# A change to a kernel

A Trainium2 kernel in raw Bass. Each change is traced through the code before it is run; then its result is given, and at the end why.

## The inputs

From the reference program:

~~~python
D_MODEL = 1024
BATCH = 1
SEQ = 256
DEPTH = 1
D_MIX = D_MODEL
HEAD_DIM = 64
NSA_HEADS = 8
NSA_KV_HEADS = 2
NSA_WIDTH = NSA_HEADS * HEAD_DIM
KV_W = NSA_KV_HEADS * HEAD_DIM
CONV_GROUPS = 8
CONV_WIDTH = D_MIX - NSA_WIDTH
CONV_K = 3
CMP_BLK = 32
CMP_STRIDE = 16
SEL_BLK = 64
SEL_TOPN = 8
WINDOW = 512
Q_BLK = 64
FORCE_SCORE = 1e4
REL_BUCKETS = 32
REL_MAX_DIST = 128
PEER_HEADS = 8
PEER_NKEYS = 128
PEER_EXPERTS = PEER_NKEYS * PEER_NKEYS
PEER_QDIM = 128
PEER_TOPK = 16
PEER_CHUNK = 128
EPS = 1e-6
IN_SIZES = (NSA_WIDTH, KV_W, KV_W, KV_W, KV_W, KV_W, KV_W, NSA_HEADS * 3,
            CONV_WIDTH, CONV_WIDTH, CONV_WIDTH)
IN_COLS = sum(IN_SIZES)
SPLIT_POINTS = tuple(int(v) for v in np.cumsum(IN_SIZES)[:-1])
ATT_HEADS = 8
ATT_HEAD_DIM = 128
ATT_WIDTH = ATT_HEADS * ATT_HEAD_DIM
MOBA_BLOCK = 256
MOBA_TOPK = 3
Q_CHUNK = 128
ROPE_THETA = 500000.0
ROPE_DIM = ATT_HEAD_DIM // 4
GDN_HEADS = 8
GDN_KDIM = 128
GDN_VDIM = 128
GDN_KWIDTH = GDN_HEADS * GDN_KDIM
def setup_inputs(seed=0):
    out = dict(first_inputs(seed))
    for name, value in second_inputs(seed + 1).items():
        if name != "x":
            out[name + "_2"] = value
    return out
def setup_inputs(seed=0):
    import zlib
    import numpy as np
    out = dict(_drawn_inputs(seed))
    spreads = {}
    factors = {'ln_ffn_g': 2.837, 'cmp_pe_k': 8.0, 'norm_attn_g': 3.153, 'norm_conv_g': 3.226}
    for name, (base, spread) in spreads.items():
        noise = np.random.default_rng([zlib.crc32(name.encode()), seed]).standard_normal(out[name].shape)
        drawn = base * np.exp(spread * noise) if base else spread * noise
        out[name] = __import__('jax').numpy.asarray(drawn.astype(out[name].dtype))
    for name, factor in factors.items():
        out[name] = (out[name] * factor).astype(out[name].dtype)
    return out
~~~

## The kernel

This version passes the check below. Parts that the changes do not touch are left out, as marked.

~~~python
import itertools
import math
from contextlib import ExitStack
import numpy as np
import concourse.bass as bass
from concourse import mybir
F32 = mybir.dt.float32
U32 = mybir.dt.uint32
ALU = mybir.AluOpType
ACT = mybir.ActivationFunctionType
AX = mybir.AxisListType.X
MUL, ADD, SUB, MAX, MIN = ALU.mult, ALU.add, ALU.subtract, ALU.max, ALU.min
P, D, S = 128, 1024, 256
# ... lines 14 to 18 left out
K_ID, K_ONE, K_UT, K_LV, K_NEG = 0, 128, 256, 384, 384 + 7 * 128
# ... lines 20 to 26 left out
V_C, V_BMOD, V_LNM, V_LNF, V_NA, V_NC, V_CW = 0, 8, 56, 64, 72, 76, 80
# ... lines 28 to 58 left out
        for after, f, args, kw, tok, inc in self.items:
# ... lines 60 to 70 left out
        self.t, self.free = t, []
# ... lines 72 to 74 left out
    def take(self):
        for _ in self.banks:
            b = self.banks[self.n % len(self.banks)]
            self.n += 1
            if b.free is not None:
                b.old, b.free = b.free, None
                return b
        raise AssertionError("no bank is free")
def build(nc, x, cst, oh, pc, cmpw, keysT, rel, rows, ab, w_mod, w_in, w_out, wq, puv,
          w_in2, wba, wbb, wo2, out, scr):
    ctx = ExitStack()
    with ctx:
# ... lines 87 to 92 left out
        PE, V, A, G, SP = (Queue(sem(n)) for n in ("s_pe", "s_dve", "s_act", "s_pool", "s_sp"))
        ps = Banks([Bank(ctx.enter_context(nc.psum_tensor(f"ps{i}", [P, 512], F32))) for i in range(8)])
        mm, tr = nc.tensor.matmul, nc.tensor.transpose
        act, cpv = nc.scalar.activation, nc.vector.tensor_copy
        tt_, ts_, stt = nc.vector.tensor_tensor, nc.vector.tensor_scalar, nc.vector.scalar_tensor_tensor
        ttr, red, rec = nc.vector.tensor_tensor_reduce, nc.vector.tensor_reduce, nc.vector.reciprocal
        K = sb("K", [P, K_END])
        PV = sb("PV", [P, V_END])
        X = sb("X", [P, 2, D])
        hT = sb("hT", [P, 8, S])
        tok2 = sb("tok2", [P, 2, D])
        acc = sb("acc", [P, 2, D])
        rowb = sb("rowb", [P, 4, D])
        abb = sb("abb", [P, 16])
        W = sb("W", [P, NSLOT, 8, 512])
        AR = sb("AR", [P, NGB * D])
        st = sb("st", [P, 64])
        modc = sb("modc", [P, 40])
        ident = K[:, K_ID:K_ID + P]
        ones = K[:, K_ONE:K_ONE + P]
        UT = K[:, K_UT:K_UT + P]
        eps = K[:, K_EPS:K_EPS + 1]
        at = [0]
        def ar(n):
            a = AR[:, at[0]:at[0] + n]
            at[0] += n
            assert at[0] <= NGB * D, at[0]
            return a
        plan = []
        for n in (0, 1, 2, 3):
# ... lines 123 to 131 stand in the diff
        for a in (4096, 5120, 4608, 5632, 6144, 6656):
            plan.append((w_in2, a, 512))
        plan += [(w_in2, 3072, 512), (w_in2, 3584, 512)]
        plan += [(w_in2, 8208, 512), (wba, 0, 512), (w_in2, 8720, 512), (wba, 512, 512)]
        plan += [(w_in2, 7168, 512), (w_in2, 7680, 512)]
        plan += [(w_in2, 9232, 512), (wbb, 0, 512), (w_in2, 9744, 512), (wbb, 512, 512)]
        plan += [(wo2, 0, 512), (wo2, 512, 512)]
        wsem = [dsem(f"s_w{i}") for i in range(NSLOT)]
        landed = {}
        def load_w(i, after=()):
            if i < len(plan):
                src, a, n = plan[i]
                for k in (0, 4):
                    landed[i] = SP.dma(nc.sync.dma_start, wsem[i % NSLOT], W[:, i % NSLOT, k:k + 4, 0:n],
                                       src[:, 8 * a + k * n:8 * a + (k + 4) * n].rearrange("p (k n) -> p k n", k=4), after=after)
        turn = [0]
        def next_w():
            i = turn[0]
            turn[0] += 1
            return i, W[:, i % NSLOT], landed[i]
        def done_w(i, tok):
            load_w(i + NSLOT, [tok])
        s_in = dsem("s_in")
        s_in2 = dsem("s_in2")
        s_in3 = dsem("s_in3")
        s_row = dsem("s_row")
        s_rows = [dsem(f"s_row{r}") for r in range(4)]
        mixT = sb("mixT", [P, 8, S])
        t_pc = A.dma(nc.scalar.dma_start, s_in, PV[:, :], pc)
# ... lines 161 to 192 left out
        R_LNF, R_POST, R_G1, R_G2 = (rowb[:, r, :] for r in range(4))
        RT = sb("RT", [P, 6 * 256])
        t_neg = V(nc.vector.memset, PT[32:33, 1, 0:8], NEG)
        b = ps.take()
        t = PE(mm, b.t[0:8, 0:383], tab, oh_sb, start=True, stop=True, after=b.old + [t_oh, t_neg])
# ... lines 198 to 200 left out
        b.free = [t]
# ... lines 202 to 204 left out
        def flip_bias():
            for q in range(4):
                b = ps.take()
                t = PE(mm, b.t[:, :], K[:, K_FLIP:K_FLIP + P], mixT[:, 2 * q:2 * q + 2, :].rearrange("p h j -> p (h j)"),
# ... lines 209 to 212 left out
        cs = st[:, 0:8]
        t_cs = A(act, cs, PV[:, V_C:V_C + 8], ACT.Silu, after=[t_pc])
        def mod_halves(b):
            parts = []
            def columns(n, buf, e, t):
                for j in range(4):
                    lhsT, one, t1 = ((buf[0:1, j * 128:j * 128 + 128], ones[0:1, 0:1], e) if j < 2 else
                                     (buf[:, j * 128:j * 128 + 128], ones[:, 0:1], t))
                    t2 = PE(mm, b.t[:, 4 * n + j:4 * n + j + 1], lhsT, one, start=True, stop=True, after=b.old + [t1, t_in])
                return t2
            for n in range(4):
                buf = hT[:, 2 * n:2 * n + 2, :].rearrange("p k t -> p (k t)")
                i, w, t_w = next_w()
                r = ps.take()
                for k in range(8):
                    tp = PE(mm, r.t[0:1, 0:256], cs[:, k:k + 1], w[:, k, 0:256], start=(k == 0), stop=(k == 7),
                            after=r.old + [t_w, t_cs])
                t = V(ts_, buf[:, 256:512], w[:, 0, 256:512], cs[:, 0:1], None, MUL, after=[t_w, t_cs])
                for k in range(1, 8):
                    t = V(stt, buf[:, 256:512], w[:, k, 256:512], cs[:, k:k + 1], buf[:, 256:512], MUL, ADD, after=[t])
                e = A(act, buf[0:1, 0:256], r.t[0:1, 0:256], ACT.Copy, after=[tp])
# ... lines 234 to 239 left out
        def mod_sum(buf, free):
            i, w, t_w = next_w()
            gtt = nc.gpsimd.tensor_tensor
            t = G(gtt, w[:, :, :], w[:, :, :], cs.unsqueeze(2).to_broadcast([P, 8, 512]), MUL, after=[t_w, t_cs])
            t = G(gtt, w[:, 0:4, :], w[:, 0:4, :], w[:, 4:8, :], ADD, after=[t])
            t = G(gtt, w[:, 0:2, :], w[:, 0:2, :], w[:, 2:4, :], ADD, after=[t])
            t = G(gtt, buf, w[:, 0, :], w[:, 1, :], ADD, after=[t] + free)
            done_w(i, t)
            return t
        def mod_cols_sum(b, c, buf, t):
            for j in range(4):
                t2 = PE(mm, b.t[:, c + j:c + j + 1], buf[:, j * 128:j * 128 + 128], ones[:, 0:1], start=True, stop=True,
                        after=b.old + [t, t_in])
            return t2
        def mod_row_mm(buf, t):
            b = ps.take()
            return b, PE(mm, b.t[:, :], ones, buf, start=True, stop=True, after=b.old + [t, t_in])
        def mod_row_add(r, n, b, t):
            o = rowb[:, r, n * 512:n * 512 + 512]
            b.free = [V(tt_, o, b.t[:, :], o, ADD, after=[t, t_rows[r]])]
            return b.free[0]
        def mod_row(r, n):
            i, w, t_w = next_w()
            b = ps.take()
            for k in range(8):
                t = PE(mm, b.t[:, :], cs[:, k:k + 1].to_broadcast([P, P]), w[:, k, :],
                       start=(k == 0), stop=(k == 7), after=b.old + [t_w, t_cs])
            done_w(i, t)
# ... lines 268 to 287 stand in the diff
            b.free = [t1]
            t2 = V(stt, sc, sc, 1.0, PV[:, g:g + 8], ADD, MUL, after=[t1])
            return sh, sc, t2
        def rms(src, n, dst, after):
            t = V(ttr, junk[:, 0:n], src, src, 1.0 / n, EPS, MUL, ADD, dst, after=after)
            t = A(act, dst, dst, ACT.Sqrt, after=[t])
            return V(rec, dst, dst, after=[t])
        def norm_x(a, rst, after_x, buf, after_buf):
            t = rms(X[:, a, :], D, rst, after_x)
            return V(ts_, buf[:, a, :], X[:, a, :], rst, None, MUL, after=[t] + after_buf)
        def tok_at(a, k):
            return tok2[:, a, k * P:k * P + P]
        def norm_T(tiles, buf, t_buf, sc, sh, after_s, both=True):
            done = []
            lo, n = tiles[0] * P, len(tiles) * P
            for k2 in range(4):
                b = ps.take()
                for kk in range(2):
                    for m, a in enumerate(tiles):
                        k = 2 * k2 + kk
                        t = PE(tr, b.t[:, kk * 256 + m * 128:kk * 256 + m * 128 + 128],
                               buf(a, k), ident, after=b.old + [t_buf[m], t_in])
                for kk in range(2):
                    k = 2 * k2 + kk
                    src, dst = b.t[:, kk * 256:kk * 256 + n], hT[:, k, lo:lo + n]
                    if both and k2 % 2 == 0:
                        if sh is None:
# ... lines 315 to 317 left out
                    elif sh is None:
                        e = A(act, dst, src, ACT.Copy, scale=sc[:, k:k + 1], after=[t] + after_s)
                    else:
                        e = A(act, dst, src, ACT.Identity, scale=sc[:, k:k + 1], bias=sh[:, k:k + 1], after=[t] + after_s)
                    done.append(e)
                b.free = [e]
            return done, t
        t_xb = [norm_x(a, st[:, 8 + a:9 + a], [t_x], tok2, []) for a in range(2)]
        b = ps.take()
        t = mod_halves(b)
        skew = bass.AP(tensor=scr.tensor, offset=0, ap=[[1, P], [384, 8], [1, 256]])
        t_sk = SP.dma(nc.sync.dma_start, s_sk, mixT[:, :, :], skew, after=[t_scr])
        for g in range(2):
            for c in (0, 2144):
                t_cw = SP.dma(nc.sync.dma_start, s_cw, cw[g * 64:g * 64 + 64, c:c + 2144], cmpw[:, c:c + 2144])
        sh1, sc1, t_m1 = mod_affine(b, t, 0, V_LNM, 0)
        t_h, t_xn = norm_T((0, 1), tok_at, t_xb, sc1, sh1, [t_m1])
        def of_k(t_r, k):
            return t_r[k:k + 1] if len(t_r) == 8 else t_r
        def feat(w, cols, rhs, t_w, t_r, b, o, m=P):
            for k in range(8):
                t = PE(mm, b.t[0:m, o:o + S], cols(w, k), rhs[:, k, :], start=(k == 0), stop=(k == 7),
                       after=b.old + [t_w] + of_k(t_r, k))
            return t
        def col(c, n=P):
            return lambda w, k: w[:, k, c:c + n]
        def token(w, c, n, rhs, a, t_w, t_r, b, o):
            for k in range(8):
                t = PE(mm, b.t[:, o:o + n], rhs[:, k, a * 128:a * 128 + 128], w[:, k, c:c + n],
# ... lines 347 to 353 stand in the diff
        i, w, t_w = next_w()
        t_q = []
        for j2 in range(2):
            b = ps.take()
            for jj in range(2):
                t = feat(w, col((2 * j2 + jj) * 128), hT, t_w, t_h, b, jj * 256)
            e = A(act, qT[:, 2 * j2:2 * j2 + 2, :], b.t[:, :].rearrange("p (j t) -> p j t", j=2), ACT.Copy, scale=0.125,
                  after=[t])
            b.free = [e]
            t_q.append(e)
        done_w(i, t)
        mod_next()
        i, w, t_w = next_w()
        t_blk = [[], []]
        for v in range(2):
            b = ps.take()
            t = feat(w, col(v * 128), hT, t_w, t_h, b, 0)
            src = b.t[:, 0:256].rearrange("p (n q) -> p q n", q=16)
            for u in range(2):
                pe = cw[:, v * 32 + u * 16:v * 32 + u * 16 + 16].unsqueeze(2).to_broadcast([P, 16, 15])
                t_blk[v].append(V(tt_, blk[:, v, u * 16:u * 16 + 16, :], src[:, :, u:u + 15], pe, ADD, after=[t, t_cw]))
            b.free = t_blk[v][-1:]
        b = ps.take()
        t = feat(w, col(256), hT, t_w, t_h, b, 0)
        t_ks = A(act, ksT, b.t[:, 0:256], ACT.Copy, after=[t])
        b.free = [t_ks]
        b = ps.take()
        for a in range(2):
            t = token(w, 384, 128, hT, a, t_w, t_h, b, 256 + a * 128)
        t_vs = A(act, vtok[:, :, 0, :], b.t[:, 256:512].rearrange("p (a d) -> p a d", a=2), ACT.Copy, after=[t])
        b.free = [t_vs]
        done_w(i, t)
        mod_next()
        t_B = flip_bias()
        i, w, t_w = next_w()
        b = ps.take()
        t = feat(w, col(0), hT, t_w, t_h, b, 0)
        t_kw = A(act, kwT, b.t[:, 0:256], ACT.Copy, after=[t])
        b.free = [t_kw]
        b = ps.take()
        for a in range(2):
            t = token(w, 128, 152, hT, a, t_w, t_h, b, a * 256)
        done_w(i, t)
        mod_next()
        src = b.t[:, :].rearrange("p (a d) -> p a d", a=2)
        t_vw = A(act, vtok[:, :, 1, :], src[:, :, 0:128], ACT.Copy, after=[t])
        t_gt = A(act, gts, src[:, :, 128:152], ACT.Sigmoid, after=[t])
        b.free = [t_gt]
        t_rows = {}
        def load_row(r, after):
            t_rows[r] = SP.dma(nc.sync.dma_start, s_rows[r], rowb[:, r, :], rows[r, :].partition_broadcast(P), after=after)
        load_row(2, [])
# ... lines 406 to 416 left out
        def compress(v):
            b = ps.take()
            for q in range(32):
                for g in range(2):
                    r = slice(g * 64, g * 64 + 64)
                    t = PE(mm, b.t[r, 0:15], cw[r, 64 + v * 2048 + q * 64:64 + v * 2048 + q * 64 + 64], blk[r, v, q, :],
# ... lines 423 to 426 left out
        def compress_k():
            b = ps.take()
            for g in range(2):
                r = slice(g * 64, g * 64 + 64)
                t = PE(mm, b.t[r, 0:15], cw[r, 64 + 4096:64 + 4160], zcmp[r, 0, 0:15], start=True, stop=True,
# ... lines 432 to 434 left out
        def compress_v():
            bs = [ps.take(), ps.take()]
            for g in range(2):
                r = slice(g * 64, g * 64 + 64)
                t = PE(mm, bs[g].t[0:15, 0:64], zcmp[r, 1, 0:15], cw[r, 64 + 4160:64 + 4224], start=True, stop=True,
# ... lines 440 to 446 left out
        Pb0, Pb1 = [tok2[:, n, :] for n in range(2)], [R_POST, R_LNF]
# ... lines 448 to 455 left out
        def cmp_s1(a):
            n = 7 if a == 0 else 15
            bs = [ps.take(), ps.take()]
            for h in range(8):
                g, j = h // 4, h % 4
                t = PE(mm, bs[g].t[:, j * 16:j * 16 + n], qT[g * 64:g * 64 + 64, j, a * 128:a * 128 + 128],
                       kcT[g * 64:g * 64 + 64, 0:n], start=True, stop=True, after=bs[g].old + t_q + [t_c["k"]])
            t_c["s", a] = bs, t
        def cmp_s2(a):
# ... lines 465 to 475 left out
            t = V(tt_, pcv, pcv, mx.unsqueeze(2).to_broadcast([P, 8, n]), SUB, after=[t])
            t_c["e", a] = A(act, pcv, pcv, ACT.Exp, after=[t])
        def cmp_s3(a):
# ... lines 479 to 486 left out
            t_c["p", a] = V(tt_, pcv, pcv, sm.unsqueeze(2).to_broadcast([P, 8, n]), MUL, after=[t])
        def add_o(a, g, lhsT, rhs, after, last):
            t = PE(mm, O[a].t[g * 64:g * 64 + 64, :], lhsT, rhs, start=not o_open[a][g], stop=last,
# ... lines 490 to 492 left out
        def cmp_turn(a, g):
            n = 7 if a == 0 else 15
            b = ps.take()
            for j in range(4):
                t = PE(tr, b.t[0:n, j * 128:j * 128 + 128], Pc[:, a, 4 * g + j, 0:n], ident, after=b.old + [t_c["p", a]])
            e = A(act, pcT[0:n, g, :], b.t[0:n, :], ACT.Copy, after=[t] + t_c.get(("o", g), []))
# ... lines 499 to 508 left out
        def scores_mm(u):
# ... lines 510 to 514 left out
            for j0 in range(0, 4, per):
                b = ps.take()
                for j in range(j0, j0 + per):
                    t = PE(mm, b.t[:, (j - j0) * nk:(j - j0) * nk + nk], qT[g * 64:g * 64 + 64, j, a * 128:a * 128 + 128],
# ... lines 519 to 536 left out
        def weigh(u):
# ... lines 538 to 542 left out
            stage[u, "e"] = V(tt_, pu_, pu_, sm2[:, u, 4:8].unsqueeze(2).to_broadcast([P, 4, nk]), MUL, after=[t])
        def turn_p(u):
# ... lines 545 to 549 left out
            for kt in range(a + 1):
                b = ps.take()
                for j in range(4):
                    t = PE(tr, b.t[:, j * 128:j * 128 + 128], pu_[:, j, kt * 128:kt * 128 + 128], ident,
                           after=b.old + [stage[u, "e"]])
                e = A(act, PT[:, u % 2, kt * 512:kt * 512 + 512], b.t[:, :], ACT.Copy, after=[t] + old)
# ... lines 556 to 568 left out
        def conv_step(j, a):
            c0, c = a * P, slice(a * P, a * P + P)
            wc = [PV[:, V_CW + r * 4 + j:V_CW + r * 4 + j + 1] for r in range(3)]
# ... lines 572 to 581 left out
        for n, dst in enumerate((cbT, ccT, None)):
            i, w, t_w = next_w()
            for j2 in range(2):
                b = ps.take()
                for jj in range(2):
                    t = feat(w, col((2 * j2 + jj) * 128), hT, t_w, t_h, b, jj * 256)
                src = b.t[:, :].rearrange("p (j t) -> p j t", j=2)
                if dst is not None:
                    e = A(act, dst[:, 2 * j2:2 * j2 + 2, :], src, ACT.Copy, after=[t])
# ... lines 591 to 595 left out
                if j2 == 1:
                    done_w(i, t)
                    mod_next()
# ... lines 599 to 605 left out
        def norm_root(key, n, src, after):
            b = ps.take()
            for j in range(4):
                t = PE(mm, b.t[:, 0:P], ones, src[:, j, :], start=(j == 0), stop=(j == 3), after=b.old + after)
# ... lines 610 to 612 left out
        def conv_mix(a):
            c = slice(a * P, a * P + P)
            n = nrm[:, a, :]
            e = V(rec, n, n, after=[t_cn["c", a]])
            for j in range(4):
                t_mk[a][4 + j] = V(stt, mixT[:, 4 + j, c], oc[:, j, c], PV[:, V_NC + j:V_NC + j + 1], n, MUL, MUL,
                                   after=[e, t_oc[a][j], t_B])
                t_mix[a].append(t_mk[a][4 + j])
        osqs = (osq0, osq0)
        rats = (nrm[:, 2, :], junk[:, 512:640])
        t_os = {}
        def attn_root(a):
            t = A(act, osqs[a], O[a].t[:, :].rearrange("p (j t) -> p j t", j=4), ACT.Square,
                  after=[stage[3 + 4 * a, "O"], stage[1 + 4 * a, "O"]] + t_c["o", 0] + t_c["o", 1] + t_jx[-1:]
                  + ([t_n[0]] if a else []))
            t_os[a] = t
            norm_root(("a", a), rats[a], osqs[a], [t])
        def attn_mix(a, free=[]):
            e = V(rec, rats[a], rats[a], after=[t_cn["a", a]])
            for j in range(4):
                t = V(stt, mixT[:, j, a * P:a * P + P], O[a].t[:, j * P:j * P + P], PV[:, V_NA + j:V_NA + j + 1],
                      rats[a], MUL, MUL, after=[e, t_os[a], t_B] + free)
                t_mk[a][j] = t
                t_mix[a].append(t)
            O[a].free = [t]
        t_mix, t_mk = [[], []], [{}, {}]
        t_mc, t_g1 = [], []
# ... lines 640 to 647 stand in the diff
        qp = mixT
        t_jx = []
        o_banks = {}
        def attn_mm(a, n, k0=0, k1=8):
            i, w, t_w = w_o[n]
            if k0 == 0:
                o_banks[a, n] = ps.take(), None
            b = o_banks[a, n][0]
            for k in range(k0, k1):
                t = PE(mm, b.t[:, :], mixT[:, k, a * P:a * P + P], w[:, k, :], start=(k == 0), stop=(k == 7),
                       after=b.old + [t_w, t_mk[a][k]])
            if k1 == 8 and a == 1:
                done_w(i, t)
            o_banks[a, n] = b, t
            t_mixfree[a] = t
        def attn_add(a, n):
            b, t = o_banks[a, n]
            o = junk[:, n * 512:n * 512 + 512]
            xs = X[:, a, n * 512:n * 512 + 512]
            e = V(tt_, o, b.t[:, :], R_G1[:, n * 512:n * 512 + 512], MUL, after=[t] + t_g1 + t_jx[-1:] + [t_cn["a", a]])
            b.free = [e]
            t_x1[a].append(V(tt_, xs, xs, o, ADD, after=[e]))
            t_jx.append(t_x1[a][-1])
        t_hx = {}
        q_bank = {}
        t_keyfree = []
# ... lines 674 to 682 left out
        def q_norm2(a, free):
# ... lines 684 to 687 left out
            t_hx[a], t_hx[a, "x"] = norm_T((a,), xnb[a], [t], sc2, sh2, [t_m2] + free, both=(a == 0))
        def q_project(a, m, js=(0, 1)):
            c = slice(a * 128, a * 128 + 128)
            i, w, t_w = w_q[m // 2]
# ... lines 692 to 694 left out
            for j in js:
                q = 2 * (m % 2) + j
                for k in range(8):
                    t = PE(mm, b.t[:, j * 128:j * 128 + 128], w[:, k, q * 128:q * 128 + 128], hT[:, k, c],
                           start=(k == 0), stop=(k == 7), after=b.old + [t_w, t_hx[a][k]])
            if js[-1] == 0:
                return
            e = A(act, qp[:, 2 * m:2 * m + 2, c], b.t[:, 0:256].rearrange("p (j t) -> p j t", j=2), ACT.Copy,
# ... lines 703 to 705 left out
            if a == 1 and m % 2:
                done_w(i, t)
        H2 = ([tok2[:, g, :] for g in range(2)],
              [mixT[:, 4 * g:4 * g + 4, :].rearrange("p k t -> p (k t)") for g in range(2)])
        def q_back(a, g, k4, free):
            c = a * 128 + g * 64
            b = ps.take()
            for kk in range(4):
                for q in range(2):
                    t = PE(mm, b.t[q * 64:q * 64 + 64, kk * 128:kk * 128 + 128], hT[:, 4 * k4 + kk, c:c + 64], ident,
                           start=True, stop=True, after=b.old + t_hx[a])
            e = A(act, H2[a][g][:, k4 * 512:k4 * 512 + 512], b.t[:, :], ACT.Copy, after=[t] + free)
            b.free = [e]
            t_h2[a].append(e)
        def key_scores(a, m):
            bs = [ps.take(), ps.take()]
            for p_ in range(2):
                for q in range(2):
                    h = 2 * m + q
                    t = PE(mm, bs[p_].t[:, q * 128:q * 128 + 128],
# ... lines 726 to 730 left out
        v16, ifl, iu = (RT[:, n * 256:n * 256 + 256].rearrange("p (h c s) -> p h c s", h=8, c=2) for n in range(3))
        iu = iu.bitcast(U32)
        cab, i12 = (RT[:, n * 256:n * 256 + 256].rearrange("p (c s) -> p c s", c=2) for n in (3, 4))
        t16, ci = RT[:, 1280:1408], RT[:, 1408:1536].bitcast(U32)
        sw = R_G2.rearrange("p (q k) -> p q k", q=4)
# ... lines 736 to 745 left out
        t_idx, t_gw = {}, {}
        t_eq = {}
        def spread(src, nh, after):
            b = ps.take()
            for q in range(2):
                for g in range(2):
                    t = PE(mm, b.t[q * 64:q * 64 + 64, g * 8 * nh:g * 8 * nh + 8 * nh], ident[:, g * 64:g * 64 + 64],
                           src.rearrange("p (m q) -> p q m", q=2)[:, q, :], start=True, stop=True, after=b.old + after)
            return b, t
        def route(a, hold):
# ... lines 756 to 758 left out
            def pieces(h0, nh, t_f, t_e):
# ... lines 760 to 767 left out
                for h in range(h0, h0 + nh):
                    t_idx[a, h] = t_new
                t = V(red, hr, g3, AX, ADD, after=[t_e])
                t = V(rec, hr, hr, after=[t])
                t = V(tt_, g3, g3, hr.unsqueeze(2).to_broadcast([P, nh, 16]), MUL, after=[t])
# ... lines 773 to 777 left out
                for h in range(h0, h0 + nh):
                    t_gw[a, h] = t
# ... lines 780 to 788 left out
            for h0, nh in groups:
# ... lines 790 to 823 left out
                for u in range(nh):
                    h = h0 + u
                    c0.append(V(tt_, cand[u].rearrange("p (i j) -> p i j", i=16),
                                v16[:, h, 0, :].unsqueeze(2).to_broadcast([P, 16, 16]),
                                v16[:, h, 1, :].unsqueeze(1).to_broadcast([P, 16, 16]), ADD, after=t_sel))
# ... lines 829 to 841 left out
                t_x = V(tt_, g3, t163[:, hs, :], t163[:, hs, 0:1].to_broadcast([P, nh, 16]), SUB, after=c3)
# ... lines 843 to 865 left out
                for c in range(2):
                    src = cab[:, c, cs_].rearrange("p (h s) -> p h s", h=nh)
                    t = V(tt_, eq, src.unsqueeze(3).to_broadcast([P, nh, 16, 16]),
                          i16.unsqueeze(1).unsqueeze(1).to_broadcast([P, nh, 16, 16]), ALU.is_equal, after=[t] + t_eq.get("hold", []))
                    yield
                    t = V(tt_, eq, eq, ifl[:, hs, c, :].unsqueeze(2).to_broadcast([P, nh, 16, 16]), MUL, after=[t])
# ... lines 872 to 882 left out
            for _ in range(3):
                for _ in range(5):
                    yield
                flush(1)
        def advance(gen, n):
            for _ in range(n):
                for _ in gen:
                    break
        qp = mixT
        conv_step(2, 0)
        conv_step(3, 0)
        turn_p(3)
        pv_(2)
        pv_(3)
        attn_root(0)
        norm_root(("c", 0), nrm[:, 0, :], cbT[:, :, 0:P], t_oc[0])
        rb = [mod_row_mm(*t_ms[4 + n]) for n in range(2)]
        attn_mix(0)
        conv_mix(0)
        for n in range(2):
            t_g1.append(mod_row_add(2, n, *rb[n]))
        attn_mm(0, 0)
        for j in range(4):
            conv_step(j, 1)
        attn_add(0, 0)
        attn_mm(0, 1)
# ... lines 909 to 925 stand in the diff
                q_back(0, g, k4, [t_hx[0, "x"]] if g == 0 else [stage[3, "T"]])
        q_project(0, 1)
        while (0, 0) not in t_idx or (0, 0) not in t_gw:
            advance(routes[0], 1)
        ring = [[n, [t_gel[0], t_gel[1], t_c["k"], t_c["v"]] + (t_mix[1] + [t_mixfree[0]] if n > 2 else [])] for n in range(5)]
        late_t = {}
        def half1():
            yield [lambda: weigh(4), lambda: scores_mm(5)]
            yield [lambda: scores_add(5), lambda: turn_p(4)]
            yield [lambda: weigh(5), lambda: pv_(4), lambda: scores_mm(6)]
            yield [lambda: scores_add(6), lambda: turn_p(5)]
            yield [lambda: weigh(6), lambda: pv_(5), lambda: q_project(0, 2)]
            yield [lambda: turn_p(6), lambda: cmp_s1(1)]
            t_keys[1] = SP.dma(nc.sync.dma_start, s_k, kT_sb[1], keys3, after=[stage[6, "T"]])
            yield [lambda: cmp_s2(1), lambda: pv_(6), lambda: scores_mm(7)]
            yield [lambda: cmp_s3(1), lambda: scores_add(7), lambda: q_project(0, 3)]
            yield [lambda: weigh(7), lambda: cmp_turn(1, 0), lambda: cmp_turn(1, 1)]
            late_t["dg"] = stage[7, "e"]
            t_dgs = [t for f in dg_free for t in f]
            t_eq["hold"] = [late_t["dg"]]
            eqbuf[0] = acc[:, 1, :].rearrange("p (h s j) -> p h s j", h=4, s=16)
            yield [lambda: turn_p(7)]
            load_row(0, [stage[7, "T"]])
            yield [lambda: pv_(7), lambda: cmp_add(1, 0), lambda: cmp_add(1, 1)]
            late_t["six"] = [stage[7, "e"]] + t_c["o", 0] + t_c["o", 1]
            ring.append([5, [stage[7, "O"]]])
# ... lines 952 to 969 left out
        def fetch(a, c):
            while (a, c // 16) not in t_idx:
                advance(routes[0], 1)
            n, free = ring.pop(0)
            return n, G.dma(nc.gpsimd.indirect_dma_start, gsem[n], GB[:, n, :], None, puv,
                            bass.IndirectOffsetOnAxis(ap=idx[:, a, c:c + 1], axis=0),
                            after=free + [t_idx[a, c // 16]])
# ... lines 977 to 980 left out
        dg_free = [[t_m2] for _ in range(NDG)]
# ... lines 982 to 985 left out
        def x2_steps(a, t_acc, free):
# ... lines 987 to 989 left out
            for n in range(2):
                c = slice(n * 512, n * 512 + 512)
                t = V(tt_, junk[:, c], E[a][n].t[:, :], R_G2[:, c], MUL, after=[t_acc[n]] + t_g2 + free)
# ... lines 993 to 998 left out
                t = V(tt_, junk[:, c], X[:, a, c], R_LNF[:, c], MUL, after=[t, t_rows[0]])
# ... lines 1000 to 1023 left out
        def qk_project(kind, a, n, free):
            if (kind, n) not in wqk:
                wqk[kind, n] = next_w()
# ... lines 1027 to 1029 left out
            if a == 1:
                done_w(i, t)
            e = A(act, rot[kind, a][:, n * 512:n * 512 + 512], b.t[:, :], ACT.Copy, after=[t] + free)
# ... lines 1033 to 1035 left out
        def qk_piece(kind, n, k0, free):
            if (kind, n) not in wqk:
                wqk[kind, n] = next_w()
# ... lines 1039 to 1042 left out
            for k in (k0, k0 + 1):
                t = PE(mm, b.t[:, :], hT[:, k, 0:P], w[:, k, :], start=(k == 0), stop=(k == 7),
                       after=b.old + [t_w_, t_hb[0][k]])
            if k0 == 6:
                e = A(act, rot[kind, 0][:, n * 512:n * 512 + 512], b.t[:, :], ACT.Copy, after=[t] + free)
                b.free = [e]
                t_rot.setdefault((kind, 0), []).append(e)
        def rope(kind, a, free):
            x3 = rot[kind, a].rearrange("p (h d) -> p h d", h=8)
            x1, x2_ = x3[:, :, 0:16], x3[:, :, 16:32]
            co = K[:, K_COS + 16 * a:K_COS + 16 * a + 16].unsqueeze(1).to_broadcast([P, 8, 16])
            si = K[:, K_SIN + 16 * a:K_SIN + 16 * a + 16].unsqueeze(1).to_broadcast([P, 8, 16])
# ... lines 1055 to 1062 left out
        t_g2 = []
        t_dot = {}
        def combine(p):
# ... lines 1066 to 1068 left out
            while (a, m // 8) not in t_gw:
                advance(routes[0], 1)
            ws = []
            for g in range(2):
# ... lines 1073 to 1075 left out
                e = A(act, w, w, ACT.Copy, scale=gwp[:, a, c:c + 1], after=[e, t_gw[a, m // 8]])
                d = (2 * p + g) % NDG
                ws.append((d, A(act, dg_at(d), fold[:, :], ACT.Copy, scale=w,
                                after=[e, t_fold] + dg_free[d] + ([late_t["dg"]] if "dg" in late_t else t_mc))))
            ends = []
            for c in range(2):
                for g in range(2):
                    n = t_dot[p, g][0]
                    d, td = ws[g]
                    e = PE(mm, E[a][c].t[64 * g:64 * g + 64, :], dg_at(d), GB[:, n, D + c * 512:D + c * 512 + 512],
# ... lines 1086 to 1093 left out
        for p in range(P):
            a, m = p // 64, p % 64
            while a == 1 and len(t_h2[1]) < 4:
                while len(t_keyfree) < 8:
                    advance(routes[0], 1)
                k = len(t_h2[1])
                q_back(1, k // 2, k % 2, [t_keyfree[7]] + t_h2[1][-1:])
                if k == 0:
                    load_row(1, [t_keyfree[7]])
            for g in range(2):
                n, t = fetch(a, 2 * m + g)
                t_dot[p, g] = n, V(ttr, GB[:, n, 0:D], GB[:, n, 0:D], H2[a][g], 1.0, 0.0, MUL, ADD,
                                   av[:, a, 2 * m + g:2 * m + g + 1], after=[t] + t_h2[a])
                t_lastdot[a] = t_dot[p, g][1]
            e = combine(p)
            u = 2 * p + 1
            for todo_ in h1:
                for f in todo_:
                    f()
                break
            advance(routes[0], 10 if p < 3 else 5 if p < 14 else 8)
            if "six" in late_t and not t_eq["open"]:
                ring.append([6, late_t.pop("six") + [t_eq["last"]]])
            if (0, 7) in t_gw and len(routes) == 1 and len(t_qp[1]) == 4:
                routes.insert(0, route(1, [t_idx[0, 7], t_gw[0, 7]]))
            if len(t_keyfree) == 8 and len(t_h2[1]) < 4:
                k = len(t_h2[1])
                q_back(1, k // 2, k % 2, [t_keyfree[7]] + t_h2[1][-1:])
                if k == 0:
# ... lines 1123 to 1132 stand in the diff
                ahead = [x2_steps(0, e_last, [])]
            if p >= 64 and ahead:
                advance(ahead[0], 1)
                if t_xb2[0] is not None and not t_hb:
                    t_, t_tp = norm_T((0,), tok_at, [t_xb2[0]], PV[:, V_PRE:V_PRE + 8], None, [])
                    t_hb.append(t_)
            if t_hb and len(qk_done) < 16:
                m, k0 = divmod(len(qk_done), 4)
                qk_done.append(qk_piece("qk"[m % 2], m // 2, 2 * k0, [t_tp, t_gw[1, 7]]))
            elif len(qk_done) == 16:
                qk_done.append(None)
                rope("q", 0, [t_x2[0]])
                rope("k", 0, t_rot["q", 0])
        assert len(qk_done) == 17
        t_gfree = [f[0] for _, f in ring]
        t_pelast = e[1]
        at[0] = 0
        gfree = t_gfree
        vA = ar(2 * D).rearrange("p (a d) -> p a d", a=2)
        qaT = ar(8 * S).rearrange("p (h t) -> p h t", h=8)
        kaT = ar(8 * S).rearrange("p (h t) -> p h t", h=8)
        oaT = ar(8 * S).rearrange("p (h t) -> p h t", h=8)
        qk = ar(16 * S).rearrange("p (h r t) -> p h r t", h=8, r=2)
        vT = ar(8 * S).rearrange("p (h t) -> p h t", h=8)
        raw = RT[:, 0:4 * 260].rearrange("p (n t) -> p n t", n=4)
        t_v = []
        t_rope, t_turn = {}, {}
        def rope_turn(kind, a):
            dst = qaT if kind == "q" else kaT
            toks = []
            for h4 in range(2):
                b = ps.take()
                for hh in range(4):
                    h = 4 * h4 + hh
                    t = PE(tr, b.t[:, hh * 128:hh * 128 + 128], rot[kind, a][:, h * 128:h * 128 + 128], ident,
                           after=b.old + t_rot[kind, a])
                e = A(act, dst[:, 4 * h4:4 * h4 + 4, a * 128:a * 128 + 128], b.t[:, :].rearrange("p (h t) -> p h t", h=4),
                      ACT.Copy, after=[t] + gfree)
# ... lines 1171 to 1177 left out
        while t_xb2[1] is None:
            advance(last, 1)
        t_xb = t_xb2[1]
        t_, t_tp = norm_T((1,), tok_at, [t_xb], PV[:, V_PRE:V_PRE + 8], None, [])
        t_hb.append(t_)
        t_hball = t_hb[0] + t_hb[1]
        advance(last, 9)
# ... lines 1185 to 1190 left out
        for n in range(2):
            i, w, t_w_ = next_w()
            for a in range(2):
                b = ps.take()
                t = token(w, 0, 512, hT, a, t_w_, t_hb[a], b, 0)
                e = A(act, vA[:, a, n * 512:n * 512 + 512], b.t[:, :], ACT.Copy, after=[t] + gfree)
                b.free = [e]
                t_v.append(e)
            done_w(i, t)
# ... lines 1200 to 1202 left out
        i, w, t_w_ = next_w()
# ... lines 1204 to 1206 left out
        done_w(i, t)
# ... lines 1208 to 1212 left out
        e = V(tt_, t2(0), src[:, :, 8:16], abb[:, 8:16].unsqueeze(1).to_broadcast([P, 2, 8]), ADD, after=[t, t_beta, t_row])
        b.free = [e]
# ... lines 1215 to 1226 left out
        t_g = V(stt, t2(6), t2(5), -1.0, abb[:, 0:8].unsqueeze(1).to_broadcast([P, 2, 8]), MUL, MUL, after=[e1, t_ea])
        gl = t2(6)
        Gt = t2(7)
        t_pad = V(nc.vector.memset, raw[:, :, 0:3], 0.0, after=gfree + [t_gw[1, 7]])
# ... lines 1231 to 1233 left out
        def conv_block(n, fill):
            i, w, t_w_ = next_w()
            for j in range(4):
                b = ps.take()
                t = feat(w, col(j * 128), hT, t_w_, t_hball, b, 0)
                if j == 3:
                    done_w(i, t)
                c = 4 * n + j
                r = c % 4
                e = A(act, raw[:, r, 3:259], b.t[:, 0:256], ACT.Copy, after=[t, t_pad] + rfree[r])
# ... lines 1244 to 1246 left out
                wc = [PV[:, V_CW2 + u * 24 + c:V_CW2 + u * 24 + c + 1] for u in range(4)]
# ... lines 1248 to 1259 left out
        def m_scores(u):
# ... lines 1261 to 1263 left out
            t = PE(mm, b.t[:, 0:nk], qaT[:, h, a * 128:a * 128 + 128], kaT[:, h, 0:nk], start=True, stop=True,
# ... lines 1265 to 1275 left out
        def m_turn(u):
            a, h = munits[u]
            b = ps.take()
            for kt in range(a + 1):
                t = PE(tr, b.t[:, kt * 128:kt * 128 + 128], Pm[:, u % NB, kt * 128:kt * 128 + 128], ident,
# ... lines 1281 to 1287 left out
        def m_pv(u):
            a, h = munits[u]
            b = ps.take()
            for kt in range(a + 1):
                t = PE(mm, b.t[:, 0:128], vA[:, kt, h * 128:h * 128 + 128], PTm[:, u % NB, kt, :],
                       start=(kt == 0), stop=(kt == a), after=b.old + [st2[u, "t"]] + t_v)
            st2[u, "O"] = t
            t = A(act, oaT[:, h, a * 128:a * 128 + 128], b.t[:, 0:128], ACT.Copy, after=[t] + gfree)
# ... lines 1296 to 1321 left out
        def l2_sums(h):
            b = ps.take()
            for q in range(4):
                t = PE(mm, b.t[:, q:q + 1], sqv[:, h % 4, q * 128:q * 128 + 128], ones[:, 0:1], start=True, stop=True,
# ... lines 1326 to 1328 left out
        def l2_diag(h):
            t = V(rec, l2r[:, h, :], l2r[:, h, :], after=[t_l2[h]])
            t_l2[h] = V(tt_, sqv[:, h % 4, :].rearrange("p (q t) -> p q t", q=4), ident.unsqueeze(1).to_broadcast([P, 4, P]),
                        l2r[:, h, :].unsqueeze(2).to_broadcast([P, 4, P]), MUL, after=[t])
        def l2_spread(h):
            b = ps.take()
            t = PE(mm, b.t[:, :], ones, sqv[:, h % 4, :], start=True, stop=True, after=b.old + [t_l2[h]])
# ... lines 1336 to 1348 left out
        t = PE(mm, b.t[:, 0:16], UT, tiny[:, 6, :], start=True, stop=True, after=b.old + [t_g])
        t_G = V(cpv, tiny[:, 7, :], b.t[:, 0:16], after=[t])
        b.free = [t_G]
# ... lines 1352 to 1359 left out
        def za_step(n):
            if n % 2 == 0:
                late["w"] = next_w()
# ... lines 1363 to 1366 left out
            if n % 2 == 1:
                done_w(i, t)
# ... lines 1369 to 1377 left out
        kG1 = R_G2.rearrange("p (h i) -> p h i", h=8)
        dec = RT[:, 0:1024].rearrange("p (n h i) -> p n h i", n=2, h=4)
# ... lines 1380 to 1382 left out
        for a in range(2):
            for g4 in range(2):
# ... lines 1385 to 1387 left out
                for hh, h in enumerate(hs):
                    t = PE(mm, b.t[:, hh * 128:hh * 128 + 128], gl[:, a, h:h + 1].to_broadcast([P, P]), UT,
# ... lines 1390 to 1397 left out
                t_dec = V(tt_, dd, dd, UT.unsqueeze(1).to_broadcast([P, 4, P]), MUL, after=[e])
# ... lines 1399 to 1404 left out
                else:
                    bk = ps.take()
                    for hh, h in enumerate(hs):
                        t = PE(tr, bk.t[:, hh * 128:hh * 128 + 128], qk[:, h, 0, 0:128], ident, after=bk.old + t_qk[h])
# ... lines 1409 to 1413 left out
                for h2 in range(2):
                    bk = ps.take()
                    for q in range(2):
                        h = 4 * g4 + 2 * h2 + q
                        t = PE(mm, bk.t[:, q * 256:q * 256 + 256], qk[:, h, 0, a * 128:a * 128 + 128],
# ... lines 1419 to 1430 left out
                for hh, h in enumerate(hs):
                    t = PE(tr, bk.t[:, hh * 128:hh * 128 + 128], vT[:, h, a * 128:a * 128 + 128], ident,
                           after=bk.old + [t_cv[16 + h]])
                e = A(act, vB[:, a, 4 * g4:4 * g4 + 4, :], bk.t[:, :].rearrange("p (h e) -> p h e", h=4), ACT.Copy,
# ... lines 1435 to 1448 left out
        def mask(l):
            return K[:, K_LV + l * 128:K_LV + l * 128 + 128].unsqueeze(1).to_broadcast([P, 4, P])
        for n in range(4):
# ... lines 1452 to 1455 left out
            t = V(tt_, tt4, ident.unsqueeze(1).to_broadcast([P, 4, P]), CT[:, n], SUB,
# ... lines 1457 to 1460 left out
            for hh in range(4):
                p_ = PE(tr, b.t[:, hh * 128:hh * 128 + 128], Tt[:, 4 * n + hh, :], ident, after=b.old + [t])
            e = A(act, Tm[:, 4 * n:4 * n + 4, :], b.t[:, :].rearrange("p (h i) -> p h i", h=4), ACT.Copy, after=[p_])
# ... lines 1464 to 1471 left out
        def gate_steps(src_T, t_src, first):
            for n in range(2):
                ig, wg, t_wg = next_w()
                ib, wb, t_wb = next_w()
                for j2 in range(2):
# ... lines 1477 to 1483 left out
                    if j2 == 1:
                        done_w(ig, t)
# ... lines 1486 to 1493 left out
                    if j2 == 1:
                        done_w(ib, t)
# ... lines 1496 to 1507 left out
        def run_filler():
            advance(fill_gen, 1)
        def cells(l):
            return (slice(0, 64), slice(64, 128)) if l < 6 else (slice(0, 128),)
        def product(l, lhsT, rhs, after):
            b = ps.take()
            for hh in range(4):
                for c in cells(l):
                    p_ = PE(mm, b.t[c, hh * 128 + c.start:hh * 128 + c.stop], lhsT[c, hh, c], rhs[c, hh, c],
# ... lines 1517 to 1527 left out
        for l in range(1, 7):
            xs = []
            for n in range(4):
# ... lines 1531 to 1533 left out
                b.free = [A(act, x4[c, :, c], src[c, :, c], ACT.Copy, after=[p_]) for c in cells(l)]
# ... lines 1535 to 1547 left out
        advance(fill_gen, 99)
        zbT = AR[:, 2 * D:4 * D].rearrange("p (h t) -> p h t", h=8)
        t_zb = []
        def zb_step(n):
            if n % 2 == 0:
                late["w"] = next_w()
# ... lines 1554 to 1557 left out
            if n % 2 == 1:
                done_w(i, t)
# ... lines 1560 to 1567 left out
        def new_values(a, g4, rhs, after):
            n = 2 * a + g4
            b = ps.take()
            for hh in range(4):
                t = PE(mm, b.t[:, hh * 128:hh * 128 + 128], Tt[:, 4 * n + hh, :], rhs[:, hh, :], start=True, stop=True,
                       after=b.old + state[n] + after)
            e = V(tt_, vn[:, n], b.t[:, :].rearrange("p (h e) -> p h e", h=4),
                  bd[:, a, 4 * g4:4 * g4 + 4].unsqueeze(2).to_broadcast([P, 4, P]), MUL, after=[t, t_beta])
# ... lines 1576 to 1580 left out
        def finish_o(b, t, a, g4):
# ... lines 1582 to 1589 left out
            if g4 == 1:
# ... lines 1591 to 1594 left out
                t_on.append(V(tt_, o, o, q.unsqueeze(2).to_broadcast([P, 8, P]), MUL, after=[e]))
# ... lines 1596 to 1599 left out
        for g4 in range(2):
            b = ps.take()
            for hh in range(4):
                h = 4 * g4 + hh
                t = PE(mm, b.t[:, hh * 128:hh * 128 + 128], kdec[:, h, :], vn[:, g4, hh, :], start=True, stop=True,
                       after=b.old + [t_vn[0, g4], t_kd[g4]])
            t_s1[g4] = A(act, S1[:, 4 * g4:4 * g4 + 4, :], b.t[:, :].rearrange("p (h e) -> p h e", h=4), ACT.Copy, after=[t])
            b.free = [t_s1[g4]]
        for g4 in range(2):
            b = ps.take()
            for hh in range(4):
                h = 4 * g4 + hh
                t = PE(mm, b.t[:, hh * 128:hh * 128 + 128], QTv[0][:, h, :], vn[:, g4, hh, :], start=True, stop=True,
# ... lines 1613 to 1615 left out
        for g4 in range(2):
            b = ps.take()
            for hh in range(4):
                h = 4 * g4 + hh
                t = PE(mm, b.t[:, hh * 128:hh * 128 + 128], kG1[:, h, :], S1[:, h, :], start=True, stop=True,
# ... lines 1621 to 1627 left out
        for g4 in range(2):
            b = ps.take()
            for hh in range(4):
                h = 4 * g4 + hh
                PE(mm, b.t[:, hh * 128:hh * 128 + 128], qk[:, h, 1, 128:256], S1[:, h, :], start=True, stop=False,
                   after=b.old + [t_qd[g4], t_s1[g4]])
                t = PE(mm, b.t[:, hh * 128:hh * 128 + 128], QTv[1][:, h, :], vn[:, 2 + g4, hh, :], start=False, stop=True,
# ... lines 1635 to 1640 left out
        for h2 in range(4):
            b = ps.take()
            for q in range(4):
                h, a = 2 * h2 + q // 2, q % 2
                t = PE(tr, b.t[:, q * 128:q * 128 + 128], ob[:, 8 * a + h, :], ident, after=b.old + t_on)
            o = obT[:, 2 * h2:2 * h2 + 2, :].rearrange("p h t -> p (h t)")
            e = V(stt, o, b.t[:, :], PV[:, V_GN:V_GN + 1], o, MUL, MUL,
# ... lines 1648 to 1650 left out
        advance(gate_steps(obT, t_obT, False), 99)
        ow = tok2
        wo = [next_w(), next_w()]
        s_out = dsem("s_out")
        ends = []
        for a in range(2):
# ... lines 1657 to 1668 left out
            for n in range(2):
                c = slice(n * 512, n * 512 + 512)
                o = ow[:, a, c]
                t = V(stt, o, bs[n].t[:, :], r, R_POST[:, c], MUL, MUL, after=[e, t_rows[1]])
# ... lines 1673 to 1724 left out
def kernel(**inputs):
# ... lines 1726 to 1752 left out
    ins = [("x", a["x"][0]), ("cst", k), ("oh", onehot), ("pc", pc), ("cmpw", cmpw), ("keysT", keysT),
           ("rel", a["rel_table"]), ("rows", rows), ("ab", ab), ("w_mod", slabs(a["w_mod"][0])),
# ... lines 1755 to 1770 left out
~~~

## The check

Each version is built for the chip and then run in the instruction-level simulator with its race detector on. The run must end, and the outputs must be finite and agree with the reference within bounds. A version can fail by a data race, a semaphore race, a deadlock, NaN or inf, wrong values, a read of memory that it has not written, or a refusal by the build. The simulator fills memory that was never written with NaN and refuses most reads of bytes that still belong to an earlier tile.

## Change 1, to the kernel above

~~~diff
--- before.py
+++ after.py
@@ -123,9 +123,8 @@
             plan.append((w_mod, n * 512, 512))
         for (a, n), m in zip(((0, 512), (512, 512), (1024, 280), (1304, 512), (1816, 512), (2328, 512)), (6, 7, 8, 9, 4, 5)):
             plan += [(w_in, a, n), (w_mod, m * 512, 512)]
+        plan += [(w_mod, 10 * 512, 512), (w_mod, 11 * 512, 512)]
         plan += [(w_out, 0, 512), (w_out, 512, 512), (wq, 0, 512), (wq, 512, 512)]
-        for n in (10, 11):
-            plan.append((w_mod, n * 512, 512))
         for a in (0, 1024, 512, 1536, 2048, 2560):
             plan.append((w_in2, a, 512))
         plan.append((w_in2, 8192, 16))
@@ -268,20 +267,14 @@
             o = rowb[:, r, n * 512:n * 512 + 512]
             b.free = [V(tt_, o, b.t[:, :], o, ADD, after=[t, t_rows[r]])]
             return b.free[0]
-        def mod_row_pieces(r):
-            for n in range(2):
-                i, w, t_w = next_w()
-                b = ps.take()
-                for k in range(8):
-                    t = PE(mm, b.t[:, :], cs[:, k:k + 1].to_broadcast([P, P]), w[:, k, :],
-                           start=(k == 0), stop=(k == 7), after=b.old + [t_w, t_cs])
-                    if k % 2:
-                        yield
-                done_w(i, t)
-                o = rowb[:, r, n * 512:n * 512 + 512]
-                b.free = [V(tt_, o, b.t[:, :], o, ADD, after=[t, t_rows[r]])]
-                t_g2.append(b.free[0])
-                yield
+        def spread_g2(n, after):
+            b = ps.take()
+            for j in range(4):
+                t = PE(mm, b.t[:, j * 128:j * 128 + 128], g2c[:, 4 * n + j:4 * n + j + 1].to_broadcast([P, P]), ident,
+                       start=True, stop=True, after=b.old + [t_g2c])
+            e = A(act, R_G2[:, n * 512:n * 512 + 512], b.t[:, :], ACT.Copy, after=[t] + after)
+            b.free = [e]
+            t_g2.append(e)
         def mod_affine(b, t, b0, g, at_):
             sh, sc = modc[:, at_:at_ + 8], modc[:, at_ + 8:at_ + 16]
             t1 = V(tt_, modc[:, at_:at_ + 16], b.t[:, 0:16], PV[:, V_BMOD + b0:V_BMOD + b0 + 16], ADD, after=[t, t_pc])
@@ -347,7 +340,7 @@
                        start=(k == 0), stop=(k == 7), after=b.old + [t_w] + of_k(t_r, k))
             return t
         t_ms = []
-        ms_buf = [RT[:, 512 * n:512 * n + 512] for n in range(3)] + [R_POST[:, 0:512], R_POST[:, 512:1024], R_LNF[:, 0:512]]
+        ms_buf = [RT[:, 512 * n:512 * n + 512] for n in range(3)] + [R_POST[:, 0:512], R_POST[:, 512:1024], R_LNF[:, 0:512]] + [R_G2[:, 512 * n:512 * n + 512] for n in range(2)]
         def mod_next():
             n = len(t_ms)
             t_ms.append((ms_buf[n], mod_sum(ms_buf[n], [])))
@@ -640,8 +633,10 @@
         s_k = dsem("s_k")
         kT_sb = (hT[:, :, P:2 * P], R_POST.rearrange("p (h k) -> p h k", h=8))
         keys3 = keysT.rearrange("p (h k) -> p h k", h=8)
+        mod_next()
         t_keys = {0: SP.dma(nc.sync.dma_start, s_k, kT_sb[0], keys3, after=[t_cv[n, j2] for n in range(3) for j2 in range(2)] + t_q
                             + [t_ks, t_vs, t_kw, t_vw] + t_blk[0] + t_blk[1])}
+        mod_next()
         w_o = [next_w(), next_w()]
         w_q = [next_w(), next_w()]
         t_x1, t_qp, t_h2, t_mixfree = [[], []], [[], []], [[], []], [None, None]
@@ -909,17 +904,22 @@
         b2 = ps.take()
         for n in range(4):
             t_mc.append(mod_cols_sum(b2, 4 * n, *t_ms[n]))
+        for n in range(2):
+            t_mg2 = mod_cols_sum(b2, 16 + 4 * n, *t_ms[6 + n])
         attn_add(0, 1)
         norm_root(("c", 1), nrm[:, 1, :], cbT[:, :, P:2 * P], t_oc[1])
         q_norm1(0)
         sh2, sc2, t_m2 = mod_affine(b2, t_mc[3], 24, V_LNF, 16)
+        g2c = modc[:, 32:40]
+        t_g2c = V(tt_, g2c, b2.t[:, 16:24], PV[:, V_BMOD + 40:V_BMOD + 48], ADD, after=[t_mg2, t_pc])
+        b2.free = b2.free + [t_g2c]
         q_norm2(0, [])
         scores_mm(4)
         q_project(0, 0)
         conv_mix(1)
         t_fold = V(tt_, fold[:, :], ident[:, 0:64], ident[:, 64:128], ADD, after=[t_in])
         scores_add(4)
-        routes = [route(0, [])]
+        routes = [route(0, [t_mg2])]
         advance(routes[0], 1)
         for g in range(2):
             for k4 in range(2):
@@ -1123,10 +1123,9 @@
                     load_row(1, [t_keyfree[7]])
             if (1, 7) in t_gw and len(routes) == 2:
                 routes.append(None)
-                load_row(3, [t_idx[1, 7], t_gw[1, 7]])
-                rows2 = mod_row_pieces(3)
+                spread_g2(0, [t_idx[1, 7], t_gw[1, 7]])
             elif len(routes) == 3 and len(t_g2) < 2:
-                advance(rows2, 1)
+                spread_g2(1, [t_idx[1, 7], t_gw[1, 7]])
             if p == 63:
                 e_last = e
             if p >= 63 and len(t_g2) == 2 and t_xb2[0] is None and not ahead:
~~~

### Trace

1. Hunks in order.
 - `plan`: w_mod slabs 10 and 11 move ahead of w_out and wq.
 - `mod_row_pieces` goes; `spread_g2` comes (a PSUM bank, `g2c`, `R_G2`, `t_g2`).
 - `ms_buf` gains entries 6 and 7, the halves of `R_G2`.
 - Two more `mod_next()` calls surround the `t_keys` DMA.
 - `mod_cols_sum(b2, 16 + 4 * n, *t_ms[6 + n])` writes columns 16 to 23 of bank `b2`; `g2c = modc[:, 32:40]` is formed by a Vector add; `b2.free` grows; `route(0, [t_mg2])`.
 - Main loop: `load_row(3, ...)` and `rows2` are replaced by two `spread_g2` calls.

2. Does the slab order match the consumers? `mod_halves` takes 0 to 3. Six pairs take 4 to 15: the odd ones go to `mod_next`, with w_mod blocks 6, 7, 8, 9, 4, 5. The two new `mod_next()` calls take 16 and 17, which are now w_mod 10 and 11. `w_o` takes 18, 19 and `w_q` takes 20, 21. The next consumer is `qk_piece` at 22, and its q0, k0, q1, k1 order is `(0, 1024, 512, 1536)`. The count before 22 is unchanged, so later indices do not shift.

3. Is `landed[i]` set at each `next_w`? `mod_sum` ends in `done_w(i, t)`, so at `w_o` slabs 0 to 17 are released and loads reach 17 + NSLOT. The four takes need 21, so NSLOT of 4 or more suffices. The old code needed 19 with 15 released, the same margin. Slabs 22 to 25 need releases of w_o and w_q at NSLOT of 4; `attn_mm` and `q_project` with `a == 1` give those before the p >= 64 pieces. Closed.

4. Can the extra waits deadlock? SP waits for Pool before reloading a slot, then issues `t_keys`; Pool waits for its slab, loaded by an earlier SP item. Every `after` token exists when its item is emitted, so all edges point backward in program order. No cycle; `t_keys` may be delayed.

5. Buffer indices: `len(t_ms)` runs 0 to 7, and `ms_buf` has 3 + 3 + 2 = 8 entries. Each `R_G2` half is 512 fp32 columns, matching `buf` in `mod_sum`. Pool writes SBUF only. The earlier `Pb1` uses `R_POST` and `R_LNF`, not `R_G2`. Uses of `R_G2` in omitted lines before this point cannot be seen.

6. Does `sw`, a view of `R_G2`, get overwritten by routing while PE still reads the sums? `route(0, [t_mg2])` passes the token, and its uses are omitted. Vector writes are covered anyway: `t_g2c` is emitted on Vector with `after=[t_mg2, t_pc]`, and `routes[0]` is advanced only later. Vector is strict FIFO, so later Vector writes start after that wait. Closed for Vector scratch.

7. Arithmetic of the columns. `mod_cols_sum` gives out[m] as the sum over p of buf[p, 128j + m], with ones as moving operand. Thus `b2` column 16 + 4n + j holds gate element (4n + j)*128 + m. The bias is `V_BMOD + 40 : V_BMOD + 48`, columns 48 to 55, ending exactly at `V_LNM = 56`. Blocks 0 to 15 and 24 to 39 already use this layout at b0 of 0 and 24; 40 to 47 are blocks 10 and 11. The host packing is omitted, but the field is 48 wide, which is 6*1024/128.

8. Is `modc[:, 32:40]` in bounds and free? `modc` is [P, 40]; the two `mod_affine` calls use 0 to 15 and 16 to 31. It fits, and no printed line uses 32 to 39 otherwise.

9. `spread_g2`: the stationary operand is one `g2c` column broadcast to [P, P], the same form as the passing `cs[:, k:k + 1].to_broadcast([P, P])`; the moving operand is `ident`. Output [m, n] is the sum over p of g2c[p]*ident[p, n], that is g2c[n] on every partition. Four 128-column products fill one 512-column bank. Each has start and stop set, and the Trainium skill's PSUM page says `first_mm` clears bits, not data, so earlier pieces survive. The result equals the old row plus bias.

10. Ordering at `R_G2` late: ACT writes with `[t_idx[1, 7], t_gw[1, 7]]`, the same tokens that guarded the old row DMA against `sw`. `x2_steps` waits on `t_g2`, now two ACT tokens, and starts only at length 2. The removed block's waits were on `t_rows[3]`; no printed line still reads it.

11. Loop trips: the first trip with `(1, 7) in t_gw` appends None and spreads half 0; the next trip takes the `elif` and spreads half 1; then the `elif` is false. `ahead` still requires p >= 63. This takes fewer trips than before, so `len(qk_done) == 17` loses no slack. Each `spread_g2` frees its bank at once, where the old generator held one across yields.

12. Bank `b2` needs care. PE order is 16 products for `t_mc`, eight for `t_mg2`, then `norm_root(("c", 1))`. But `mod_affine(b2, t_mc[3], 24, ...)` lets Vector read `b2.t[:, 0:16]` after `t_mc[3]` only. Can PE be writing columns 16 to 23 of that bank meanwhile? The PSUM page makes a TensorE write and a VectorE read of one bank and quadrant a collision even at different columns. The explicit wait does not forbid it.

13. Is there an indirect order? `norm_root` puts a PE group after `t_mg2`, and matmuls complete in program order. If its root is then taken on ACT and `q_norm1(0)` has an ACT square root followed by a Vector reciprocal, as `rms` does, ACT's FIFO and that Vector wait put `mod_affine` after `t_mg2`. Both bodies are omitted. If `q_norm1` stops at the square root, the order is missing and only timing separates the accesses: Vector first does two 512-column operations and, probably, a 1024-column reduction. This stays open.

14. The release of `b2` is sound: `mod_affine` sets `b.free = [t1]`, no `take` follows before `b2.free + [t_g2c]`, so the next owner waits for both readers. The `t_g2c` read waits on the last PE write, so it cannot collide.

15. Weighing: plan, indices, algebra, buffers and bank releases close. The only ranked fault is a possible bank conflict at `mod_affine` on `b2`, dependent on hidden `q_norm1` and timing; the riskiest new access is the column 16 to 23 write. The `norm_root` and `q_norm1` calls standing between give a plausible closing chain. The forecast is a pass, with a bank conflict as the main alternative.

Verdict before the run: it passes the check (chance of passing: 70 in 100).

### Result

The version failed with a data race.

~~~text
PsumBankConflict: PSUM bank conflict (core 0): DVE READ(ps5) and the earlier PE WRITE(ps5) both use PSUM bank 5, partitions 0-31, and nothing orders them: the earlier instruction is PE instruction #497 and engine DVE is only synchronized with PE instructions through #489.
Prior Instruction I-630 :  PE Matmult out=[dt.float32@ps5_set+23:[[512, 128], [1, 1]]] in=[dt.float32@K_set+128:[[1618, 128], [1, 1]], dt.float32@rowb_set+3968:[[4096, 128], [1, 128]]] start_tensor_calc=True stop_tensor_calc=True tile_size=(128, 128) tile_position=(0, 0)  update:S[s_pe]++1
Current Instruction I-4037 : DVE TensorTensor wait:S[s_pe]>=59 out=[dt.float32@modc_set+16:[[40, 128], [1, 16]]] in=[dt.float32@ps5_set:[[512, 128], [1, 16]], dt.float32@PV_set+32:[[197, 128], [1, 16]]] op=AluOpType.add  update:S[s_dve]++1
~~~

## Trying a fix

Step 12 found this fault: PE #497, writing `ps5` column 23, is the last `t_mg2` product, eight past #489, where `t_mc[3]` stands. The read of `b2.t[:, 0:16]` waits for `t_mc[3]` alone; step 13's hoped-for order is absent. `mod_affine` must wait for `t_mg2`.

~~~diff
--- before.py
+++ after.py
@@ -910,5 +910,5 @@
         norm_root(("c", 1), nrm[:, 1, :], cbT[:, :, P:2 * P], t_oc[1])
         q_norm1(0)
-        sh2, sc2, t_m2 = mod_affine(b2, t_mc[3], 24, V_LNF, 16)
+        sh2, sc2, t_m2 = mod_affine(b2, t_mg2, 24, V_LNF, 16)
         g2c = modc[:, 32:40]
         t_g2c = V(tt_, g2c, b2.t[:, 16:24], PV[:, V_BMOD + 40:V_BMOD + 48], ADD, after=[t_mg2, t_pc])
~~~

All 24 column products of `b2` are then complete before Vector reads the bank, since `t_mg2` is the last of them and matmuls complete in order. The wait points to an item already emitted, so it adds no cycle, bank or buffer. What remains is a fault that the conflict hid, likely around `R_G2` in left-out routing lines or the late `spread_g2` writes. A pass is the likelier outcome. Chance of passing: 83 in 100.

The patched version passed the check.

The run confirms that the wait on `t_mg2` cures the fault, with none hidden behind it in this check; the patched version was not run on a chip. It excludes the overlap of the `mod_affine` read with the eight new matmuls, as the bank rule requires. The rest of the change stays. The forecast's worry over `R_G2` in left-out lines was a guess, and no such fault appeared.

## Why change 1 failed

The rule, from the Trainium skill's PSUM page and enforced by the check, is that two engines may not touch one bank and quadrant unordered, even at disjoint columns. Before the change, `t_mc[3]` was the last PE write to `b2` ahead of the read, so that wait covered the bank. A chip would be exposed too: an overlap raises `PSUM_COLLISION` and mostly gives the reader wrong data.

The trace in hindsight. Step 12 found the exact pair and the right rule, and noted that "The explicit wait does not forbid it." Step 13 supposed a chain from `norm_root` through ACT into a Vector wait in `q_norm1(0)`, and rightly left it open: the end of `norm_root` and all of `q_norm1` are left out, though the matmuls of `norm_root` are printed, against the step's "Both bodies are omitted." The deciding slip is in step 15, which called it "a plausible closing chain" and forecast a pass. That order was assumed, not shown, and the message refutes it.

The printed Vector wait on the root's token, `after=[t_cn["c", a]]` in `conv_mix(1)`, is emitted after `mod_affine`. The tokens printed for the read are `after=[t, t_pc]`, with `t` = `t_mc[3]`. The later `t_g2c` add does wait on the new matmuls, but stands after the faulty read. Step 14's closing of that second read is sound.

To carry over. When a change adds matmuls to a PSUM bank that another engine also uses, check that each access by that engine to the same quadrants is ordered against every one of them, by its own wait or through a chain that the code shows, even where the columns differ.
